# A change to a kernel

A Trainium2 kernel in raw Bass. Each change is traced through the code before it is run; then its result is given, and at the end why.

## The inputs

From the reference program:

~~~python
D_MODEL = 1024
BATCH = 1
SEQ = 256
DEPTH = 2
GRID_W = 64
CTX_LEN = 256
EPS = 1e-6
A_WIDTH = 512
A_CONV = 3
B_HEADS = 4
B_DK = 128
B_DV = 128
B_CONV = 3
B_CHUNK = 64
B_QK = B_HEADS * B_DK
B_VW = B_HEADS * B_DV
IN_EVEN = 3 * A_WIDTH + 2 * B_QK + 2 * B_VW + 4 * B_HEADS
MIX_EVEN = A_WIDTH + B_VW
C_HEADS = 8
C_Q_LORA = 384
C_KV_LORA = 256
C_NOPE = 128
C_ROPE = 64
C_VDIM = 128
C_QBLOCK = 128
IN_ODD = C_Q_LORA + C_KV_LORA + C_ROPE
MIX_ODD = C_HEADS * C_VDIM
ROPE_BASE = 10000.0
P_HEADS = 8
P_NKEYS = 128
P_NEXP = P_NKEYS * P_NKEYS
P_DKEY = 128
P_TOPK = 16
P_BLOCK = 128
N_EVEN = (DEPTH + 1) // 2
N_ODD = DEPTH // 2
kernel_name = 'hybrid_conv_deltanet_mla_peer_dit'
~~~

The reference program's inputs, by name, type and shape:

~~~text
x: float32 [1, 256, 1024]
c: float32 [1, 1024]
ctx: float32 [1, 256, 1024]
c_ctx: float32 [1024]
w_mod: float32 [2, 1024, 6144]
b_mod: float32 [2, 6144]
norm1: float32 [2, 1024]
norm2: float32 [2, 1024]
ev_w_in: float32 [1, 1024, 3600]
ev_a_conv: float32 [1, 3, 512]
ev_qkv_conv: float32 [1, 3, 1536]
ev_a_log: float32 [1, 2, 4]
ev_dt_bias: float32 [1, 2, 4]
ev_o_norm: float32 [1, 128]
ev_w_out: float32 [1, 1024, 1024]
od_w_in: float32 [1, 1024, 704]
od_q_norm: float32 [1, 384]
od_kv_norm: float32 [1, 256]
od_w_uq: float32 [1, 384, 1536]
od_w_ukv: float32 [1, 256, 2048]
od_w_out: float32 [1, 1024, 1024]
p_w_q: float32 [2, 1024, 1024]
p_keys: float32 [2, 8, 2, 128, 64]
p_u: float32 [2, 16384, 1024]
p_v: float32 [2, 16384, 1024]
norm_f: float32 [1024]
~~~

## The kernel

This version passes the check below. Parts that the changes do not touch are left out, as marked.

~~~python
from contextlib import ExitStack
import numpy as np
import concourse.bass as bass
from concourse import mybir
F32 = mybir.dt.float32
U32 = mybir.dt.uint32
ALU = mybir.AluOpType
ACT = mybir.ActivationFunctionType
AX = mybir.AxisListType.X
P = 128
D = 1024
KT = D // P
NTOK = 4
EPS = 1e-6
HB = 4
DK = 128
HC = 8
NOPE, ROPE, VD = 128, 64, 128
QL, KVL = 384, 256
UNITS = 2 * HC
PH = 8
NKEY = 128
TOPK = 16
GRID_W = 64
LEVELS = [1, 2, 4, 8, 16, 32, 64]
IDENT, ONES, LE, GT, GE, LT = range(6)
NCONST = 6
BLOCK_LEVELS = LEVELS[:-1]
NMASK = 2 * len(BLOCK_LEVELS) + 3
RING = 8
GRP = 2
SLOTS = PH * TOPK
NBANK = 8
NBANK_FIRST = 6
NBANK_SUMS = 4
HALF = P // 2
class Order:
    def __init__(self, sem, events):
        self.sem = sem
        self.events = list(events)
        self.at = {e: i + 1 for i, e in enumerate(self.events)}
        assert len(self.at) == len(self.events)
        self.done = 0
    def count(self, event):
        return self.at[event]
    def mark(self, ins, event):
        assert self.events[self.done] == event, (self.events[self.done], event)
        self.done += 1
        ins.then_inc(self.sem, 1)
class Steps:
    def __init__(self, eng, sem):
        self.eng, self.sem, self.n = eng, sem, 0
    def __call__(self, *instructions):
        for ins in instructions:
            ins.then_inc(self.sem, 1)
            self.n += 1
        self.eng.wait_ge(self.sem, self.n)
PART = "part of a stage"
def together(*chains):
    live = list(chains)
    while live:
        for chain in list(live):
            for y in chain:
                if y is not PART:
                    break
                yield PART
            else:
                live.remove(chain)
        yield
def blank(n):
    for _ in range(n):
        yield
SECOND_CHUNK = 8
def both_chunks(chunk, s):
    def later(q):
        yield from blank(SECOND_CHUNK)
# ... lines 77 to 83 stand in the diff
                if y is not PART:
                    break
        if i >= MODS_FROM and n < len(MODS):
# ... lines 87 to 92 stand in the diff
        g.extend(("ht", "m0", t, h) for t in (2 * s, 2 * s + 1) for h in range(2))
        yield
    g.append(("ab", s))
    yield
    for j in range(6):
        yield
        g.append(("pq", s, j))
        if j == 1:
            g.append(("cum", s))
        if j >= 2:
            g.append(("sumsq", s, j - 2))
        yield
    yield
def rest_groups(s, g):
    for b in range(4):
        yield
        g.append(("ga", s, b))
        yield
    for j in range(2):
        yield
        g.append(("bg", s, j))
        yield
    for t in (2 * s, 2 * s + 1):
        yield
        g.append(("z", t))
        yield
def mixer_groups(s, g):
    tiles = (2 * s, 2 * s + 1)
    def chunk(q):
        yield
        for n in ("D", "KK", "QK"):
            g.extend((n, q, d) for d in range(2))
            yield
        g.append(("AT", q))
        yield
        g.extend(("intraT", q, d) for d in range(2))
        yield
        for lv in LEVELS[1:]:
            g.append(("P1", q, lv))
            yield
            g.extend((n, q, lv) for n in (("XBX", "YBY") if lv != LEVELS[-1] else ("XBX",)))
            yield
        for n in ("KS", "vT", "QS", "kT", "vnew", "intraV", "dS"):
            g.extend((n, q, d) for d in range(2))
            yield
    yield from both_chunks(chunk, s)
    g += [("ybT", t) for t in tiles] + [("out0", t, c) for t in tiles for c in range(2)]
    if s == 0:
        g += [("ht", "p0", 0, h) for h in range(2)] + [("q0a",), ("s0", 0, 0)]
        g += [("ht", "p0", 1, h) for h in range(2)] + [("q0b",), ("q0", 0, 2)]
        for h in range(3, PH):
            g += [("q0", 0, h), ("s0", h % 2, (h - 2) // 2)]
        g += [("s0", t, 3) for t in tiles]
    else:
        g += [("ht", "p0", t, h) for t in tiles for h in range(2)]
        for h in range(PH):
            g += [("q0", s, h)] + ([("s0", tiles[h % 2], h // 2 - 1)] if h >= 2 else [])
        g += [("s0", t, 3) for t in tiles]
    yield from blank(N_COLUMNS)
OUT_STEP = HC + 3
TURN_STEP = 13
EARLY_TILES = (0, 1, 2)
AT_STEP = {1: [("v", 3, 0)], 2: [("v", 3, 1)], 3: [("qn", 3, 0)], 4: [("qn", 3, 1)], 5: [("qr", 3)],
           6: [("qrT", 3)], OUT_STEP: [("out1", 2, c) for c in range(2)],
           TURN_STEP: [("ht", "p1", 2, h) for h in range(2)], TURN_STEP + 1: [("q1", 2, 0)],
           TURN_STEP + 2: [("s1", 2, 0, p) for p in range(2)]}
def early_groups(g):
    g.append(("mcol",))
    for t in EARLY_TILES:
        g += [("ht", "m1", t, h) for h in range(2)] + [("lkv", t)] + ([("lq", t)] if t >= 2 else [])
        g += [("ckvT", t)] + ([("cqT", t)] if t >= 2 else [])
        g += [("kn", t, i) for i in range(2)] + [("v", t, c) for c in range(2)]
def attention_groups(g):
    g += [("qr", 2)] + [("qn", 2, i) for i in range(2)] + [("qrT", 2)]
    g += [("ht", "m1", 3, h) for h in range(2)] + [("lkv", 3), ("lq", 3), ("ckvT", 3)]
    g += [("kn", 3, i) for i in range(2)] + [("cqT", 3)]
    for u in range(UNITS + 3):
        g += AT_STEP.get(u, [])
        if u % 2 == 0:
            g += [("sc", v) for v in (u, u + 1) if v < UNITS]
        g += [(n, v) for n, v in (("pT", u - 2), ("oT", u - 3)) if 0 <= v < UNITS]
def late_groups(g):
    pair = lambda t, j: [("q1", t, j)] + [("s1", t, j, p) for p in range(2)]
    g += [("out1", 3, 0)] + pair(2, 1) + [("out1", 3, 1)] + pair(2, 2) + pair(2, 3)
    g += [("ht", "p1", 3, h) for h in range(2)]
    for j in range(4):
        g += pair(3, j)
def group_names():
    first = [("ht", "m0", t, h) for t in (0, 1) for h in range(2)]
    for stages in (qkv_groups(0, first),):
        whole(stages)
    beside(mixer_groups(0, first), rest_groups(0, first))
    for stages in (qkv_groups(1, first), rest_groups(1, first), mixer_groups(1, first)):
        whole(stages)
    second = []
    early_groups(second)
    attention_groups(second)
    late_groups(second)
    return first + second
# ... lines 192 to 198 stand in the diff
def w_in_loads():
    last = {3: ("pq", 0, 1), 4: ("pq", 0, 3), 5: ("pq", 0, 5), 1: ("ga", 0, 3), 2: ("ga", 0, 3),
            0: ("bg", 0, 1), 6: ("z", 1)}
    return [(("w_in", c), last[c]) for c in W_IN_ORDER]
HALF_LOADS = [((3, 0), ("pq", 1, 0)), ((3, 1), ("pq", 1, 1)), ((4, 0), ("pq", 1, 2)), ((4, 1), ("pq", 1, 3)),
              ((5, 0), ("pq", 1, 4)), ((5, 1), ("pq", 1, 5)),
              ((1, 0), ("ga", 1, 1)), ((2, 0), ("ga", 1, 1)), ((1, 1), ("ga", 1, 3)), ((2, 1), ("ga", 1, 3)),
# ... lines 206 to 215 stand in the diff
def build(nc, T, out):
    with ExitStack() as ctx:
        def sb(name, shape, dt=F32):
            return ctx.enter_context(nc.sbuf_tensor(name, shape, dt))
        def sem(name):
            return ctx.enter_context(nc.semaphore(name))
        consts = sb("consts", [P, NCONST * P + NMASK * HALF])
        x = sb("x", [P, NTOK, D])
        wring = sb("wring", [P, 3 * 4096])
        arena = sb("arena", [P, 28672])
        small = sb("small", [P, 1024])
        conv_w = sb("conv_w", [P, 16, 3])
        late = sb("late", [P, 1536])
        straight = sb("straight", [P, D])
        score_left = sb("score_left", [P, 2 * NKEY])
        cand = sb("cand", [P, TOPK * TOPK])
        cand_left = sb("cand_left", [P, TOPK * TOPK])
        onehot = sb("onehot", [P, 2, TOPK, TOPK])
        iota16 = sb("iota16", [P, TOPK])
        top_val = sb("top_val", [P, 2, TOPK])
        top_idx = sb("top_idx", [P, 2, TOPK], U32)
        best = sb("best", [P, TOPK])
        best_pos = sb("best_pos", [P, TOPK], U32)
        pos_ab = sb("pos_ab", [P, 2, TOPK], U32)
        sel_ab = sb("sel_ab", [P, 2, TOPK])
        gate_stat = sb("gate_stat", [P, 3])
        gate_exp = sb("gate_exp", [P, TOPK])
        expert_cur = sb("expert_cur", [P, 2, TOPK], U32)
        gate_cur = sb("gate_cur", [P, 2, TOPK])
        dots = sb("dots", [P, 2, TOPK])
        acts = sb("acts", [P, 2, TOPK])
        coef = sb("coef", [P, 2, TOPK])
        diag = sb("diag", [P, RING, P])
        ps = ctx.enter_context(nc.psum_tensor("ps", [P, 8, 512], F32))
        mods = nc.dram_tensor("mods", (2, 2, 6, D), F32, kind="Internal").ap()
        def const(i):
            return consts[:, i * P:(i + 1) * P]
        def block_mask(i, n):
            return consts[:, NCONST * P + i * HALF:NCONST * P + (i + n) * HALF].rearrange("p (d c) -> p d c", d=n)
        def rows_of(i):
            return slice(i * HALF, (i + 1) * HALF)
        def area(at, *shape, of=None):
            n = int(np.prod(shape))
            flat = arena if of is None else of
            assert at + n <= flat.shape[1]
            a = flat[:, at:at + n]
            if len(shape) == 1:
                return a
            names = "abcd"[:len(shape)]
            return a.rearrange(f"p ({' '.join(names)}) -> p {' '.join(names)}",
                               **{k: s for k, s in zip(names[:-1], shape)})
        mod_row = [straight[:, P * k:P * k + P] for k in range(4)]
        norm_row = [diag[:, k, :] for k in range(4)]
        hT = area(0, KT, 512)
        STREAM = 12288
        hbuf0 = [area(16384, 2, D), area(10240, 2, D, of=wring)]
        def mixer_memory(s):
            flat = arena if s == 0 else wring
            m = {n: area(1024 * i, 2, 512, of=flat) for i, n in enumerate(("lg", "gam", "intra"))}
            m["intraT"] = [area(3072 + 1024 * i, 2, 512, of=flat) for i in range(2)]
            m["Xf"] = [area(1024 * i, 2, 512, of=flat) for i in range(2)]
            m["vn"] = m["intra"]
            work = (16384 if s == 0 else 7936, 5120)
            for i, n in enumerate(("X", "Y", "A", "P1s", "Bm")):
                m[n] = [area(at + 512 * i, 2 * HB, HALF, of=flat) for at in work]
            m["Aoff"] = [area(at + 2560, HB, HALF, of=flat) for at in work]
            shift = STREAM * s
            m["hT0"] = area(24576, KT, 256) if s == 0 else area(8192, KT, 256, of=wring)
            m["squares"] = area(4096, 4, 512) if s == 0 else area(10240, 2, 512, of=wring)
            m["lengths"] = area(6144, 4, 512) if s == 0 else area(11264, 2, 512, of=wring)
            m["cg"] = area(13312, 2, 256) if s == 0 else area(10240, 2, 256, of=wring)
            m["u"] = area(13824, 2, 256) if s == 0 else area(10752, 2, 256, of=wring)
            m["qkv"] = area(8192 + shift, 12, 256)
            m["z"] = area(11264 + shift, 2, 512)
            m["ya"] = area(14336 + shift, 4, 256)
# ... lines 291 to 306 left out
        S = area(27648, 2, 512)
# ... lines 308 to 381 left out
        N_FIRST = GROUPS.index(("ht", "m0", 2, 0))
        product = Order(sem("product_done"), GROUPS)
# ... lines 384 to 391 left out
        mod_done = sem("mod_chunk_done")
# ... lines 393 to 396 left out
        bc_landed = {n: sem("landed_" + "_".join(map(str, n))) for n in bc_names}
# ... lines 398 to 459 left out
        N_ATTENTION = GROUPS.index(("sc", 0))
        N_LATE = GROUPS.index(("out1", 3, 0))
        place_of, uses = {}, [0] * NBANK
        for i, name in enumerate(GROUPS):
# ... lines 464 to 493 left out
        for name, last, slot in LOADS:
            slot_uses[slot] += 1
            load_at[name] = (slot, slot_uses[slot], last_use[slot])
            last_use[slot] = last
        def weight_slot(slot):
            return area(20480, 4096) if slot == 3 else wring[:, slot * 4096:(slot + 1) * 4096]
        def weights(eng, name):
            slot, use, _ = load_at[name]
            eng.wait_ge(w_landed[slot], 16 * use)
            return weight_slot(slot)
        def load_weight(sp, name, src):
            slot, _, before = load_at[name]
            if before is not None and before[0] == "mod":
                sp.wait_ge(mod_done, MODS.index(before[1:]) + 1)
            elif before is not None:
                sp.wait_ge(product.sem, product.count(before))
            k, n = src.shape[1], src.shape[2]
            dst = weight_slot(slot)[:, 0:k * n].rearrange("p (k n) -> p k n", k=k)
            sp.dma_start(dst, src).then_inc(w_landed[slot], 16)
        half_at = [name for name, _ in HALF_LOADS]
        def half_slot(i):
            return wring[:, (i % 4) * 2048:(i % 4 + 1) * 2048]
        def load_half(sp, i):
# ... lines 517 to 519 left out
            else:
                sp.wait_ge(product.sem, product.count((("out0", 1, 1), ("q0", 0, 3))[i // 2]))
            if c == 6:
                src = T["ev_w_in"][512 * half:512 * half + 512, 3072:3584].rearrange("(k p) n -> p k n", p=P)
                dst = half_slot(i).rearrange("p (k n) -> p k n", k=4)
            else:
                src = ktiles(T["ev_w_in"], 512 * c + 256 * half, 512 * c + 256 * half + 256)
                dst = half_slot(i).rearrange("p (k n) -> p k n", k=KT)
            sp.dma_start(dst, src).then_inc(half_landed[i % 4], 16)
        def half_weights(eng, c, half):
            i = half_at.index((c, half))
            eng.wait_ge(half_landed[i % 4], 16 * (i // 4 + 1))
            return half_slot(i)
        def w_in_block(eng, s, c, b):
            if s == 0:
                w = weights(eng, ("w_in", c)).rearrange("p (k n) -> p k n", k=KT)
# ... lines 536 to 538 left out
        def ktiles(w, lo, hi):
            return w.rearrange("(k p) n -> p k n", p=P)[:, :, lo:hi]
# ... lines 541 to 550 left out
        def level_masks(lv):
            return block_mask(1 + 2 * BLOCK_LEVELS.index(lv), 2)
# ... lines 553 to 598 left out
        def norm_take(eng, copy, stage, t, half, slot, dst=None):
            bank = in_bank(eng, ("ht", stage, t, half))
            free_bank(copy((hT if dst is None else dst)[:, 4 * half:4 * half + 4, tok(slot)], bank.rearrange("p (k t) -> p k t", k=4)),
# ... lines 602 to 607 left out
        def modulated_act(act, s, t):
            act.wait_ge(column_taken, N_COLUMNS)
# ... lines 610 to 614 left out
        def modulated_dve(dve, s, t):
            dve.wait_ge(column_taken, N_COLUMNS)
# ... lines 617 to 635 left out
        def mixer_dma(sp, s):
# ... lines 637 to 642 left out
            for c in range(2):
                load_weight(sp, ("w_out0", s, c), ktiles(T["ev_w_out"], c * 512, (c + 1) * 512))
            wait_stored(sp, 5)
            sp.dma_start(m["gate"], mods[0, s, 2].partition_broadcast(P)).then_inc(bc_landed["g0", s], 16)
# ... lines 647 to 649 left out
            sp.dma_start(m["modbc"], mods[0, s, 3:5].partition_broadcast(P)).then_inc(bc_landed["p0", s], 16)
            for c in range(2):
                load_weight(sp, ("w_q0", s, c), ktiles(T["p_w_q"][0], c * 512, (c + 1) * 512))
# ... lines 653 to 658 left out
        def mixer_act(act, s):
# ... lines 660 to 706 left out
            for i, t in enumerate(tiles):
# ... lines 708 to 713 left out
            for i, t in enumerate(tiles):
                free_bank(copy(m["yb"][:, :, tok(i)], heads(in_bank(act, ("ybT", t)))), ("ybT", t))
            yield
            if s == 0:
# ... lines 718 to 725 left out
                for h in range(2, PH):
                    free_bank(copy(m["qT"][:, h, :], in_bank(act, ("q0", s, h))[:, 0:256]), ("q0", s, h))
# ... lines 728 to 735 left out
            for _ in range(WEIGHT_STAGES + 8):
                yield
            for i, t in enumerate(tiles):
# ... lines 739 to 741 left out
            for i, t in enumerate(tiles):
                norm_take(act, copy, "p0", t, 0, i, m["hT"])
                yield
            for _ in range(WEIGHT_STAGES):
                yield
            for h in range(PH):
                free_bank(copy(m["qT"][:, h, :], in_bank(act, ("q0", s, h))[:, 0:256]), ("q0", s, h))
# ... lines 749 to 753 left out
        def mixer_dve(dve, s):
# ... lines 755 to 897 left out
            for i, t in enumerate(tiles):
# ... lines 899 to 910 left out
            if s == 0:
                dve.wait_ge(bc_landed["g0", s], 16)
                dve.wait_ge(bc_landed["p0", s], 16)
                for t in tiles:
                    for c in range(2):
                        residual_half(dve, "out0", "m0", t, c, m["gate"], m["rows"])
# ... lines 917 to 923 left out
            for _ in range(WEIGHT_STAGES):
                yield
            dve.wait_ge(bc_landed["g0", s], 16)
            for t in tiles:
                for c in range(2):
                    yield
                    residual_half(dve, "out0", "m0", t, c, m["gate"], m["rows"])
                    yield
            dve.wait_ge(bc_landed["p0", s], 16)
            for i, t in enumerate(tiles):
# ... lines 934 to 937 left out
            for i, t in enumerate(tiles):
                norm_take(dve, V.tensor_copy, "p0", t, 1, i, m["hT"])
                yield
            for _ in range(WEIGHT_STAGES):
# ... lines 942 to 948 left out
        def accumulate(dst, pairs, first=True, last=True):
            for i, (l, r) in enumerate(pairs):
                ins = nc.tensor.matmul(dst, l, r, start=first and i == 0, stop=last and i == len(pairs) - 1)
            return ins
        def mixer_pe(pe, s):
# ... lines 954 to 981 left out
            def scores(t, j):
                pe.wait_ge(bc_landed["keys0", s], 16)
                bank = out_bank(pe, ("s0", t, j))
                for k in range(2):
                    h = 2 * j + k
                    taken(pe, ("q0", s, h) if s or h >= 2 else ("q0a",) if t == 0 else ("q0b",))
# ... lines 988 to 991 left out
            def first_scores():
                w = [weights(pe, ("w_out0", s, c)).rearrange("p (k n) -> p k n", k=KT) for c in range(2)]
                pe.wait_ge(ya_ready, 2)
                banks = {}
                for t in tiles:
                    for c in range(2):
                        banks[t, c] = out_bank(pe, ("out0", t, c))
# ... lines 999 to 1002 left out
                for t in tiles:
                    taken(pe, ("ybT", t))
                    for c in range(2):
                        product.mark(accumulate(banks[t, c], [(m["yb"][:, k, tok(t)], w[c][:, 4 + k, :])
                                                              for k in range(4)], False, True), ("out0", t, c))
                w = weights(pe, ("w_q0", s, 0)).rearrange("p (k n) -> p k n", k=KT)
# ... lines 1009 to 1019 left out
                for h in range(2, PH):
                    w = weights(pe, ("w_q0", s, h // 4)).rearrange("p (k n) -> p k n", k=KT)
                    bank = out_bank(pe, ("q0", s, h))
                    product.mark(accumulate(bank[:, 0:256], [(w[:, k, (h % 4) * P:(h % 4 + 1) * P], m["hT"][:, k, :])
                                                             for k in range(KT)]), ("q0", s, h))
# ... lines 1025 to 1121 left out
            for i, t in enumerate(tiles):
# ... lines 1123 to 1125 left out
            for _ in range(WEIGHT_STAGES):
                yield
            pe.wait_ge(ya_ready, 2 * s + 2)
            for i, t in enumerate(tiles):
                taken(pe, ("ybT", t))
                for c in range(2):
                    w = weights(pe, ("w_out0", s, c)).rearrange("p (k n) -> p k n", k=KT)
                    bank = out_bank(pe, ("out0", t, c))
# ... lines 1134 to 1138 left out
                    product.mark(last, ("out0", t, c))
# ... lines 1140 to 1142 left out
            for i, t in enumerate(tiles):
                norm_pe(pe, "p0", t, m["hx2"][:, i, :])
                yield
            for _ in range(WEIGHT_STAGES):
# ... lines 1147 to 1150 left out
            for h in range(PH):
                w = weights(pe, ("w_q0", s, h // 4)).rearrange("p (k n) -> p k n", k=KT)
                bank = out_bank(pe, ("q0", s, h))
# ... lines 1154 to 1156 left out
                product.mark(last, ("q0", s, h))
# ... lines 1158 to 1165 left out
        def qkv_pe(pe, s):
            M = nc.tensor.matmul
            h = MEM[s]["hT0"]
            tiles = (2 * s, 2 * s + 1)
            if s:
                yield
                yield
                for i, t in enumerate(tiles):
                    norm_pe(pe, "m0", t, hbuf0[s][:, i, :])
                yield
            for t in tiles:
                for half in range(2):
                    taken(pe, ("ht", "m0", t, half))
            pe.wait_ge(w_ab_landed, 16)
            bank = out_bank(pe, ("ab", s))
            for i in range(2):
                last = accumulate(bank[:, 16 * i:16 * i + 16], [(h[:, k, tok(i)], w_ab[:, k, :]) for k in range(KT)])
            product.mark(last, ("ab", s))
            yield
            for j in range(6):
                bank = out_bank(pe, ("pq", s, j))
                for i in range(2):
                    b = 2 * j + i
                    w = w_in_block(pe, s, 3 + b // 4, b % 4)
                    last = accumulate(bank[:, 256 * i:256 * i + 256], [(w[:, k, :], h[:, k, :]) for k in range(KT)])
                    if i == 0:
                        yield
                product.mark(last, ("pq", s, j))
                if j == 1:
                    pe.wait_ge(sp_dve, 2 * s + 2)
                    bank = out_bank(pe, ("cum", s))
                    for n, masks in enumerate((SUM_TO, SUM_REST)):
                        for d in range(2):
                            at = 16 * n + 8 * d
                            M(bank[:, at:at + 8].rearrange("p (t h) -> p t h", t=2), const(masks[d]),
                              gdec[:, 2 * s:2 * s + 2, 4 * d:4 * d + 4], start=True, stop=True)
                    product.mark(M(bank[:, 32:48], const(ONES), small[:, 152 + 16 * s:168 + 16 * s], start=True, stop=True),
                                 ("cum", s))
                if j >= 2:
                    squares = MEM[s]["squares"]
                    pe.wait_ge(square_ready.sem, square_ready.count((s, j - 2)))
                    bank = out_bank(pe, ("sumsq", s, j - 2))
                    product.mark(M(bank, const(ONES), squares[:, (j - 2) % squares.shape[1], :], start=True, stop=True),
                                 ("sumsq", s, j - 2))
                yield
            yield
        def qkv_act(act, s):
# ... lines 1213 to 1217 left out
            if s:
                act.wait_ge(product.sem, product.count(("q0", 0, 7)))
                for i, t in enumerate((2, 3)):
# ... lines 1221 to 1270 left out
        def qkv_dve(dve, s):
# ... lines 1272 to 1278 left out
            if s:
                yield
                for i, t in enumerate((2, 3)):
# ... lines 1282 to 1330 left out
        def rest_pe(pe, s):
# ... lines 1332 to 1350 left out
            for i in range(2):
                t = 2 * s + i
                bank = out_bank(pe, ("z", t))
                for half in range(2):
                    if s == 0:
                        w = weights(pe, ("w_in", 6))[:, 2048 * half:2048 * half + 2048]
# ... lines 1357 to 1410 left out
                yield
            taps(2)
            yield PART
            gated_input(3)
            yield
            yield
            taps(3)
            yield PART
            for j in range(2):
                two = ya[:, 2 * j:2 * j + 2, :]
                bank = in_bank(dve, ("bg", s, j)).rearrange("p (b n) -> p b n", b=2)
                free_bank(V.tensor_tensor(two, two, bank, ALU.mult), ("bg", s, j))
                taken(dve, ("bg", s, j))
                dve.sem_inc(ya_ready, 1)
                yield
                if j == 0:
                    yield
            yield from blank(3)
        def is_gain(n):
            return (MODS[n][1] // 2) % 3 == 1
        def quarters(row):
            return row.rearrange("(g n) -> g n", g=4)
        def load_mod_rows(pool, n):
            i, c = MODS[n]
            cols = slice((c % 2) * 512, (c % 2) * 512 + 512)
            for s in range(2):
                pool.dma_start(mod_row[n % 4][s:P:32], quarters(T["b_mod"][i, c // 2, cols])).then_inc(
                    row_landed[n % 4], 16)
                if is_gain(n):
                    pool.dma_start(norm_row[n % 4][s:P:32], quarters(T["norms"][i, c // 6, cols])).then_inc(
                        row_landed[n % 4], 16)
        def mod_pe(pe, n):
            w = weights(pe, ("mod",) + MODS[n]).rearrange("p (k g n) -> p k g n", k=KT, g=4)
            if n >= 2:
                pe.wait_ge(mod_taken, n - 1)
                pe.wait_ge(column_taken, min(n - 1, N_COLUMNS))
            for k in range(KT):
                for g in range(4):
                    last = nc.tensor.matmul(ps[32 * g:32 * g + 2, 6 + n % 2, 0:P], sT[:, 2 * k:2 * k + 2],
                                            w[:, k, g, :], start=(k == 0), stop=(k == KT - 1))
            last.then_inc(mod_done, 1)
        def mod_dve(dve, n):
            V = nc.vector
            dve.wait_ge(row_landed[n % 4], 32 * sum(1 + is_gain(m) for m in range(n % 4, n + 1, 4)))
            dve.wait_ge(mod_done, n + 1)
            rows = [(mod_row[n % 4][32 * g:32 * g + 2], 32 * g) for g in range(4)]
            last = [V.tensor_tensor(row, ps[at:at + 2, 6 + n % 2, 0:P], row, ALU.add) for row, at in rows][-1]
            last.then_inc(mod_taken, 1)
            dve.wait_ge(mod_taken, n + 1)
            if is_gain(n):
                dve_step(*[V.scalar_tensor_tensor(out=row, in0=row, scalar=1.0, in1=norm_row[n % 4][at:at + 2],
                                                  op0=ALU.add, op1=ALU.mult) for row, at in rows])
            dve.sem_inc(rows_ready, 1)
        def store_mod_rows(pool, n):
            i, c = MODS[n]
            for s in range(2):
                pool.dma_start(quarters(mods[i, s, c // 2, (c % 2) * 512:(c % 2) * 512 + 512]),
                               mod_row[n % 4][s:P:32]).then_inc(rows_stored[n % 2], 16)
        def column_pe(pe, n):
            pe.wait_ge(rows_ready, n + 1)
            nc.tensor.transpose(ps[:, 6 + n % 2, P:2 * P], mod_row[n], const(IDENT)).then_inc(column_done, 1)
        def column_dve(dve, n):
            dve.wait_ge(column_done, n + 1)
            turned = ps[:, 6 + n % 2, P:2 * P].rearrange("p (g r) -> p g r", g=4)[:, :, 0:2]
            at = 4 * (n % 2)
            nc.vector.tensor_copy(mod_columns[:, n // 2, at:at + 4, :], turned).then_inc(column_taken, 1)
        def first_block(block):
            @block.sync
            def _(sp):
                def load_mod(n):
                    i, c = MODS[n]
                    load_weight(sp, ("mod", i, c), ktiles(T["w_mod"][i], c * 512, (c + 1) * 512))
                sp.dma_start(sTin, T["c_cols"]).then_inc(c_landed, 16)
                sp.dma_start(x[:, 0:2, :], T["ctx"].rearrange("(t p) d -> p t d", p=P)).then_inc(x_landed, 16)
                for n in range(N_COLUMNS):
                    load_mod(n)
# ... lines 1487 to 1495 stand in the diff
            def _(pool):
                nc.gpsimd.memset(eps_col, EPS).then_inc(eps_ready, 1)
                nc.gpsimd.memset(straight[:, 0:4 * P], 0.0).then_inc(rows_zero, 1)
                pool.dma_start(consts[:, :], T["consts"]).then_inc(consts_landed, 16)
                pool.wait_ge(rows_zero, 1)
                for n in range(4):
                    load_mod_rows(pool, n)
                pool.dma_start(iota16[:, :], T["iota16"]).then_inc(consts_landed, 16)
                pool.dma_start(conv_w[:, :, :], T["conv_w"]).then_inc(consts_landed, 16)
                pool.dma_start(alog, T["a_log"].partition_broadcast(P)).then_inc(consts_landed, 16)
                pool.dma_start(dtb, T["dt_bias"].partition_broadcast(P)).then_inc(consts_landed, 16)
                pool.dma_start(ogain, T["o_norm"].partition_broadcast(P)).then_inc(consts_landed, 16)
                for n in range(len(MODS)):
                    pool.wait_ge(rows_ready, n + 1)
                    store_mod_rows(pool, n)
                    if n:
                        wait_stored(pool, n - 1) if n > 1 else pool.wait_ge(rows_stored[0], 32)
                    if n and n + 3 < len(MODS):
                        if n <= N_COLUMNS:
                            pool.wait_ge(column_done, n)
                        load_mod_rows(pool, n + 3)
                wait_stored(pool, len(MODS) - 1)
            @block.scalar
            def _(act):
                act.wait_ge(c_landed, 16)
                nc.scalar.activation(sT, sTin, ACT.Silu).then_inc(silu_c, 1)
                act.wait_ge(eps_ready, 1)
                for t in range(2):
                    norm_act(act, "m0", t, hbuf0[0][:, t, :], (x_landed, 16))
                for t in range(2):
                    modulated_act(act, 0, t)
                act.wait_ge(consts_landed, 6 * 16)
                whole(qkv_act(act, 0))
                beside(mixer_act(act, 0), rest_act(act, 0))
            @block.vector
            def _(dve):
                for t in range(2):
                    norm_scale_dve(dve, t, hbuf0[0][:, t, :])
                for n in range(N_COLUMNS):
                    mod_dve(dve, n)
                    column_dve(dve, n)
# ... lines 1537 to 1543 stand in the diff
                s_ready.done += 1
                beside(mixer_dve(dve, 0), rest_dve(dve, 0), lambda n: mod_dve(dve, n))
            @block.tensor
            def _(pe):
                pe.wait_ge(silu_c, 1)
                mod_pe(pe, 0)
                pe.wait_ge(consts_landed, 6 * 16)
                for t in range(2):
                    norm_pe(pe, "m0", t, hbuf0[0][:, t, :])
                for n in range(1, N_COLUMNS):
# ... lines 1554 to 1560 stand in the diff
            return NBANK_SUMS + 2 * i + c
        def sum_of(i, o):
            return ps[rows_of(o), sum_bank(i, 0):sum_bank(i, 0) + 2, :]
        KEYS_SLOT = 12288 // (2 * D)
        def sums_pool(pool, G, par, k, table):
            pool.wait_ge(slot_free, G * TOPK + k + 1)
            if G == 0 and k == KEYS_SLOT:
                pool.wait_ge(product.sem, product.count(("s0", 1, 3)))
            nc.gpsimd.indirect_dma_start(
                ring[:, k % RING, :], None, table,
                bass.IndirectOffsetOnAxis(ap=expert_cur[:, par, k:k + 1], axis=0),
            ).then_inc(slot_landed[k % RING], 16)
        def sums_of_heads_pool(pool, heads, table):
            for G in heads:
                pool.wait_ge(ranked, G + 1)
                for k in range(TOPK):
                    sums_pool(pool, G, G % 2, k, table)
        def sums_act(act, G, par, j):
            g = slice(j * GRP, (j + 1) * GRP)
            act.wait_ge(dots_ready, G * GROUPS_OF_HEAD + j + 1)
            act_step(nc.scalar.activation(acts[:, par, g], dots[:, par, g], ACT.Gelu))
            act_step(*[nc.scalar.activation(coef[:, par, k:k + 1], acts[:, par, k:k + 1], ACT.Copy,
                                            scale=gate_cur[:, par, k:k + 1])
                       for k in range(j * GRP, (j + 1) * GRP)])
            for k in range(j * GRP, (j + 1) * GRP):
                nc.scalar.activation(diag[:, k % RING, :], const(IDENT), ACT.Copy,
                                     scale=coef[:, par, k:k + 1]).then_inc(diag_ready, 1)
        def gate_exp_act(act, G):
            act.wait_ge(gmax_ready, G + 1)
            nc.scalar.activation(gate_exp[:, :], best[:, :], ACT.Exp, bias=gate_stat[:, 0:1],
                                 accum_out=gate_stat[:, 1:2]).then_inc(gexp_ready, 1)
        def head_act(act, G, par, rank_next, between=lambda: None):
            act.wait_ge(ranked, G + 1)
            for j in range(GROUPS_OF_HEAD):
                if j in STAGE_AT:
                    between()
                sums_act(act, G, par, j)
                if j == 1 and rank_next:
                    gate_exp_act(act, G + 1)
        def tile_summed(eng, T_):
            eng.wait_ge(slot_free, (T_ + 1) * SLOTS + RING)
        def tile_sum_act(act, T_, place):
            tile_summed(act, T_)
            for i in range(2):
                nc.scalar.copy(place.rearrange("p (a b) -> p a b", a=2)[rows_of(i)], sum_of(i, 1 - i)).then_inc(
                    peer_crossed, 1)
        def tile_sum_dve(dve, T_, place):
            tile_summed(dve, T_)
            for i in range(2):
                nc.vector.tensor_copy(straight.rearrange("p (a b) -> p a b", a=2)[rows_of(i)], sum_of(i, i)).then_inc(
                    peer_straight, 1)
            dve.wait_ge(peer_straight, 2 * T_ + 2)
            dve.wait_ge(peer_crossed, 2 * T_ + 2)
            dve_step(nc.vector.tensor_tensor(place, place, straight[:, :], ALU.add))
        def tile_open_pe(pe, T_):
            if T_ == 0:
                sum_banks_taken(pe, uses_first)
                pe.wait_ge(mod_taken, len(MODS))
            elif T_ == NTOK:
                sum_banks_taken(pe, uses)
            else:
                sums_copied(pe, T_ - 1)
        def sums_copied(pe, T_):
            pe.wait_ge(peer_crossed, 2 * T_ + 2)
            pe.wait_ge(peer_straight, 2 * T_ + 2)
        def head_pe(pe, G, between=lambda: None):
            for j in range(GROUPS_OF_HEAD):
                if j in STAGE_AT:
                    between()
                opens = j == 0 and G % PH == 0
                if opens:
                    tile_open_pe(pe, G // PH)
                pe.wait_ge(diag_ready, G * TOPK + GRP * j + GRP)
                for c in range(2):
                    for i in range(2):
                        for s in range(GRP):
                            slot, o = (GRP * j + s) % RING, (i + s) % 2
                            last = nc.tensor.matmul(ps[rows_of(o), sum_bank(i, c), :],
                                                    diag[rows_of(i), slot, rows_of(i)],
                                                    ring[rows_of(i), slot, D + 512 * c:D + 512 * c + 512],
# ... lines 1641 to 1646 left out
        def rank_dve(G, par):
# ... lines 1648 to 1652 left out
            step(*[V.max(top_val[:, p, 0:8], cur) for p, cur, _ in both])
            yield
            step(*[V.max_index(top_idx[:, p, 0:8], top_val[:, p, 0:8], cur) for p, cur, _ in both],
                 *[V.match_replace(left, top_val[:, p, 0:8], cur, -3e38) for p, cur, left in both])
            yield
            step(*[V.max(top_val[:, p, 8:16], left) for p, _, left in both])
            yield
            step(*[V.max_index(top_idx[:, p, 8:16], top_val[:, p, 8:16], left) for p, _, left in both],
# ... lines 1661 to 1699 left out
        def rank_steps(rank, first, last):
            for _ in range(first, last):
                next(rank)
        def head_dve(dve, G, place, rank_next, rank_after, between=lambda starts: None, sum_before=lambda: None):
            for k in range(TOPK):
                slot = k % RING
                dve.wait_ge(slot_landed[slot], (G * (TOPK // RING) + k // RING + 1) * 16)
                ins = nc.vector.tensor_tensor_reduce(
                    out=ring[:, slot, 0:D], in0=ring[:, slot, 0:D], in1=place, scale=1.0, scalar=0.0,
# ... lines 1709 to 1735 left out
        def peer_gate_dma(sp):
            for s in range(2):
                sp.dma_start(peer_gate[:, s, :], mods[0, s, 5].partition_broadcast(P)).then_inc(bc_landed["pg0",], 16)
# ... lines 1739 to 1801 left out
        LATENT_PLACE = {"lkv": (QL, KVL, 0), "lq": (0, QL, 1)}
# ... lines 1803 to 1812 left out
        def rope(dve, dst, src, t, nh, tmp, last_read=None):
# ... lines 1814 to 1818 left out
            ins = [V.tensor_tensor(tmps[i], s4[:, :, :, b, :], cs[c], ALU.mult) for i, (b, c) in enumerate(parts)]
# ... lines 1820 to 1827 left out
        def latent_dve(dve, name, t):
# ... lines 1829 to 1840 left out
            assert lat_ready.events[lat_ready.done] == (name, t)
            lat_ready.done += 1
            dve.sem_inc(lat_ready.sem, 1)
        def turn_latent_pe(pe, name, t):
# ... lines 1845 to 1847 left out
            lo, n, _ = LATENT_PLACE[source]
# ... lines 1849 to 1950 left out
        def sums_and_mixer(block):
            table = T["experts0"]
            @block.sync
            def _(sp):
# ... lines 1955 to 1959 left out
                load_late(sp, "kv1", w_kv1, ktiles(T["od_w_in"], QL, QL + KVL + ROPE))
                load_late(sp, "ukv", w_ukv, ktiles(T["ukv"], 0, HC * (NOPE + VD)))
# ... lines 1962 to 1964 left out
                wait_stored(sp, len(MODS) - 1)
                for s in range(2):
                    sp.dma_start(mod_rows1[16 * s:16 * s + 16], mods[1, s, 0:2].rearrange("v (k p) -> (v k) p", p=P)).then_inc(
                        bc_landed["m1",], 16)
                sp.wait_ge(product.sem, product.count(("ckvT", 1)))
                load_late(sp, "q_1", w_q_1, ktiles(T["od_w_in"], 0, QL))
                sp.wait_ge(product.sem, product.count(("v", 2, 1)))
                sp.dma_start(keys1, T["keys1"]).then_inc(bc_landed["keys1",], 16)
                load_late(sp, "uq_r", w_uq_r, ktiles(T["uq_rope"], 0, HC * ROPE))
                load_late(sp, "uq_n", w_uq_n, ktiles(T["uq_nope"], 0, HC * NOPE))
            @block.gpsimd
            def _(pool):
                sums_of_heads_pool(pool, range(4 * PH), table)
            @block.scalar
            def _(act):
# ... lines 1980 to 1986 left out
            def _(pe):
                between = [weave(in_turn(qkv_pe(pe, 1), rest_pe(pe, 1), mixer_pe(pe, 1))),
# ... lines 1989 to 1992 left out
            def _(dve):
                weaves = [by_part(behind(qkv_dve(dve, 1), rest_dve(dve, 1), mixer_dve(dve, 1))),
# ... lines 1995 to 2005 left out
        def second_block(block):
# ... lines 2007 to 2013 left out
            def _(sp):
                tile_summed(sp, NTOK - 1)
                load_late(sp, "ukv_3", w_ukv_3, ktiles(T["ukv"], 0, HC * (NOPE + VD)))
                sp.wait_ge(product.sem, product.count(("lq", 3)))
                load_late(sp, "q1_0", w_q1[0], ktiles(T["p_w_q"][1], 0, 256))
                sp.wait_ge(product.sem, product.count(("qn", 3, 1)))
                load_late(sp, "out1_0", w_out1[0], ktiles(T["od_w_out"], 0, 512))
                sp.wait_ge(product.sem, product.count(("qr", 3)))
                load_late(sp, "out1_1", w_out1[1], ktiles(T["od_w_out"], 512, 1024))
            @block.gpsimd
            def _(pool):
                pool.wait_ge(x_ready.sem, x_ready.count(("p0", 3)))
                pool.dma_start(shift_p1, mods[1, 1, 3].partition_broadcast(P)).then_inc(bc_landed["p1",], 16)
                pool.dma_start(scale_p1, mods[1, 1, 4].partition_broadcast(P)).then_inc(bc_landed["p1",], 16)
                pool.wait_ge(product.sem, product.count(("qn", 2, 1)))
                pool.dma_start(gate1, mods[1, 1, 2].partition_broadcast(P)).then_inc(bc_landed["g1",], 16)
            @block.scalar
            def _(act):
# ... lines 2032 to 2074 left out
            def _(dve):
                V = nc.vector
                step = dve_step
                def rope_queries(t):
                    rope(dve, qrope, in_bank(dve, ("qr", t)), t, HC, rtmp, ("qr", t))
                    assert qr_ready.events[qr_ready.done] == t
# ... lines 2081 to 2126 left out
            def _(pe):
# ... lines 2128 to 2153 left out
                whole(latent_pe(pe, "lkv", 3))
                whole(latent_pe(pe, "lq", 3))
# ... lines 2156 to 2327 left out
        def last_sums(block):
            tiles, G0 = (2, 3), 4 * PH
            @block.gpsimd
            def _(pool):
# ... lines 2332 to 2334 left out
            def _(act):
# ... lines 2336 to 2340 left out
                for i, t in enumerate(tiles):
                    norm_act(act, "f", t, hfin[:, i, :], (x_ready.sem, x_ready.count(("p1", t))))
            @block.tensor
            def _(pe):
# ... lines 2345 to 2348 left out
            def _(dve):
# ... lines 2350 to 2355 left out
                for i, t in enumerate(tiles):
                    norm_dve(dve, dve_step, "f", t, hfin[:, i, :], gain_f, None)
            @block.sync
            def _(sp):
                sp.wait_ge(product.sem, product.count(("oT", UNITS - 1)))
                load_late(sp, "q1_1", w_q1[1], ktiles(T["p_w_q"][1], 256, 512))
                sp.wait_ge(product.sem, product.count(("out1", 3, 0)))
                load_late(sp, "q1_2", w_q1[2], ktiles(T["p_w_q"][1], 512, 1024))
                sp.wait_ge(product.sem, product.count(("out1", 3, 1)))
                sp.dma_start(peer_gate1, mods[1, 1, 5].partition_broadcast(P)).then_inc(bc_landed["pg1",], 16)
                sp.dma_start(gain_f, T["norm_f"].partition_broadcast(P)).then_inc(bc_landed["nf",], 16)
                for i, t in enumerate(tiles):
# ... lines 2368 to 2370 left out
        with nc.Block() as block:
            for part in (first_block, sums_and_mixer, second_block, last_sums):
                part(block)
def constants():
# ... lines 2375 to 2377 left out
    mats.append(r == c)
# ... lines 2379 to 2390 left out
def kernel(**inputs):
# ... lines 2392 to 2401 left out
    arrays = {
# ... lines 2403 to 2406 left out
        "ev_w_in": a["ev_w_in"][0],
# ... lines 2408 to 2419 left out
    feed, T = {}, {}
    for name, v in arrays.items():
        feed[f"in_{name}"] = np.ascontiguousarray(v)
        T[name] = nc.dram_tensor(f"in_{name}", v.shape, F32, kind="ExternalInput").ap()
# ... lines 2424 to 2427 left out
~~~

## The check

Each version is built for the chip and then run in the instruction-level simulator with its race detector on. The run must end, and the outputs must be finite and agree with the reference within bounds. A version can fail by a data race, a semaphore race, a deadlock, NaN or inf, wrong values, a read of memory that it has not written, or a refusal by the build. The simulator fills memory that was never written with NaN and refuses most reads of bytes that still belong to an earlier tile.

## Change 1, to the kernel above

~~~diff
--- before.py
+++ after.py
@@ -77,7 +77,7 @@
         yield from chunk(q)
     return together(chunk(2 * s), later(2 * s + 1))
 def beside(main, rest, part=lambda n: None):
-    n = N_COLUMNS
+    n = N_COLUMNS + len(MODS_EARLY)
     for i, _ in enumerate(y for y in main if y is not PART):
         for _ in range(2):
             for y in rest:
@@ -87,6 +87,10 @@
             part(n)
             n += 1
     assert n == len(MODS)
+def with_mods(main, part):
+    for i, _ in enumerate(main):
+        if i in MODS_EARLY:
+            part(N_COLUMNS + MODS_EARLY.index(i))
 def qkv_groups(s, g):
     if s:
         yield from blank(2)
@@ -192,7 +196,10 @@
 MODS = [(i, c) for i in range(2) for c in range(12)]
 N_COLUMNS = 4
 MODS_FROM = 8
+MODS_EARLY = (2, 4, 5, 6, 8, 9, 10, 12)
 W_IN_ORDER = (3, 4, 5, 1, 2, 0, 6)
+FIRST_LOADS = [(3, 0), (4, 1), ("mod", 2), ("mod", 3), ("mod", 2), (5, 0), ("mod", 3), ("mod", 2), (1, 1), ("mod", 3),
+               ("mod", 2), (2, 0), ("mod", 3), (0, 2), (6, 3)]
 def whole(stages):
     for _ in stages:
         pass
@@ -206,10 +213,19 @@
               ((0, 0), ("bg", 1, 0)), ((0, 1), ("bg", 1, 1)), ((6, 0), ("z", 3)), ((6, 1), ("z", 3))]
 def weight_loads():
     mods = [(("mod", i, c), ("mod", i, c)) for i, c in MODS]
-    loads = mods[:N_COLUMNS] + w_in_loads() + mods[N_COLUMNS:]
-    loads += [(("w_out0", 0, c), ("out0", 1, c)) for c in range(2)]
-    loads += [(("w_q0", 0, c), ("q0", 0, 4 * c + 3)) for c in range(2)]
-    loads = [(n, last, i % 4) for i, (n, last) in enumerate(loads)]
+    last_of, n = dict(w_in_loads()), N_COLUMNS
+    loads = [(*mod, i) for i, mod in enumerate(mods[:N_COLUMNS])]
+    for what, slot in FIRST_LOADS:
+        if what == "mod":
+            loads.append((*mods[n], slot))
+            n += 1
+        else:
+            loads.append((("w_in", what), last_of["w_in", what], slot))
+    assert n == N_COLUMNS + len(MODS_EARLY)
+    others = mods[n:]
+    others += [(("w_out0", 0, c), ("out0", 1, c)) for c in range(2)]
+    others += [(("w_q0", 0, c), ("q0", 0, 4 * c + 3)) for c in range(2)]
+    loads += [(name, last, (1, 0, 2, 3, 1, 3, 0, 2, 3, 1, 0, 2, 3, 0, 1, 2)[i]) for i, (name, last) in enumerate(others)]
     loads += [(("w_out0", 1, c), ("out0", 3, c), c) for c in range(2)]
     loads += [(("w_q0", 1, c), ("q0", 1, 4 * c + 3), c) for c in range(2)]
     return loads
@@ -1487,9 +1503,14 @@
                 sp.dma_start(w_ab, ktiles(T["ev_w_in"], 3584, 3600)).then_inc(w_ab_landed, 16)
                 sp.wait_ge(x_landed, 16)
                 sp.dma_start(x[:, 2:4, :], T["x"].rearrange("(t p) d -> p t d", p=P)).then_inc(x_landed, 16)
-                for c in W_IN_ORDER:
-                    load_weight(sp, ("w_in", c), ktiles(T["ev_w_in"], c * 512, (c + 1) * 512))
-                for n in range(N_COLUMNS, len(MODS)):
+                n = N_COLUMNS
+                for what, _ in FIRST_LOADS:
+                    if what == "mod":
+                        load_mod(n)
+                        n += 1
+                    else:
+                        load_weight(sp, ("w_in", what), ktiles(T["ev_w_in"], what * 512, (what + 1) * 512))
+                for n in range(N_COLUMNS + len(MODS_EARLY), len(MODS)):
                     load_mod(n)
                 mixer_dma(sp, 0)
             @block.gpsimd
@@ -1537,7 +1558,7 @@
                 for t in range(2):
                     modulated_dve(dve, 0, t)
                 dve.wait_ge(consts_landed, 6 * 16)
-                whole(qkv_dve(dve, 0))
+                with_mods(qkv_dve(dve, 0), lambda n: mod_dve(dve, n))
                 dve.sem_inc(slot_free, RING)
                 dve_step(nc.vector.memset(S[:, :, :], 0.0))
                 dve.sem_inc(s_ready.sem, 1)
@@ -1554,7 +1575,7 @@
                     mod_pe(pe, n)
                     column_pe(pe, n - 1)
                 column_pe(pe, N_COLUMNS - 1)
-                whole(qkv_pe(pe, 0))
+                with_mods(qkv_pe(pe, 0), lambda n: mod_pe(pe, n))
                 beside(mixer_pe(pe, 0), rest_pe(pe, 0), lambda n: mod_pe(pe, n))
         GROUPS_OF_HEAD = TOPK // GRP
         def sum_bank(i, c):
~~~

### Trace

**Step 1. Hunks in order.**
- `beside`: the counter `n` starts at `N_COLUMNS + len(MODS_EARLY)` = 12, not 4.
- `with_mods`: new. It walks every yield of `main`, PART included, and calls `part` at the indices in `MODS_EARLY`.
- Constants: `MODS_EARLY` (8 indices) and `FIRST_LOADS` (15 entries).
- `weight_loads`: new order and slots. Touches weight slots 0–3 and `w_landed`.
- Sync queue: issues loads in the new order.
- Vector and tensor queues: `qkv_dve(dve, 0)` and `qkv_pe(pe, 0)` run under `with_mods`, which moves mods 4–11 into qkv. Touches banks 6–7, `mod_done`, `mod_taken`, `rows_ready`, `mod_row`, `norm_row`.

**Step 2. Counts and names.** `FIRST_LOADS` holds seven w_in entries (3, 4, 5, 1, 2, 0, 6) and eight "mod" entries, so `assert n == N_COLUMNS + len(MODS_EARLY)` gives 12 == 12. `others` has 12 mods plus 4 weights, 16 entries against a 16-entry slot tuple. `W_IN_ORDER` is still read by `w_in_loads`. `MODS_EARLY` sits beside `N_COLUMNS`, which `beside` already read when called. Names and lengths close.

**Step 3. Does `w_landed` order match the issue order?** LOADS order is mods 0–3, `FIRST_LOADS`, mods 12–23, then `w_out0`, `w_q0`. The sync queue issues mods 0–3, the same `FIRST_LOADS` loop, `range(12, 24)`, then `mixer_dma`, which loads `w_out0` before `w_q0`. A load into a slot waits for the last consumer of the previous one, and that consumer waited for `16 * use`, so two loads never share a slot's semaphore in flight. Per-slot counts agree.

**Step 4. PE positions.** For s = 0, `qkv_pe` yields once after `ab` (index 0). Then j yields at 2j+1 (mid) and 2j+2 (end), and a last yield has index 13. The order is therefore pq0, mod4 (2), pq1 and cum, mod5 (4), half of pq2, mod6 (5), pq2, mod7 (6), pq3, mod8 (8), half of pq4, mod9 (9), pq4, mod10 (10), pq5, mod11 (12). All eight are called.

**Step 5. Can the in-order sync queue block ahead of something PE needs?** Run it:
- w_in3 to slot 0 waits mod_done ≥ 1; w_in4 to slot 1 waits ≥ 2; mod4 to slot 2 waits ≥ 3; mod5 to slot 3 waits ≥ 4.
- mod6 to slot 2 waits mod4 (≥ 5), which PE runs after pq0 on w_in3.
- w_in5 to slot 0 waits ("pq",0,1), which needs w_in3 and, by the PE order, mod4, both issued.
- mod7 to slot 3 waits mod5 (≥ 6); mod8 to slot 2 waits mod6 (≥ 7).
- w_in1 to slot 1 waits ("pq",0,3), which lies before mod8 on PE and needs only w_in4 and mods up to 7, all issued.
- mod9 to slot 3 waits mod7; mod10 to slot 2 waits mod8.
- w_in2 to slot 0 waits ("pq",0,5). Before it PE needs w_in5, mod9 and mod10, all issued; mod11 comes after pq5.
- mod11 to slot 3 waits mod9 (≥ 10); w_in0 to slot 2 waits mod10; w_in6 to slot 3 waits mod11.

No wait points forward.

**Step 6. The tail.** mod12 (slot 1) follows w_in1, last read at ga(0,3); mod13 (0) follows w_in2, the same; mod14 (2) follows w_in0, bg(0,1); mod15 (3) follows w_in6, z(1). After that 16→12, 17→15, 18→13, 19→14, 20→17, 21→16, 22→18, 23→19. `w_out0` takes slots 3 and 0 behind mods 20 and 22; `w_q0` takes 1 and 2 behind 21 and 23. In `beside`, mods start at main index 8, after 18 rest steps; `rest_groups` has 16 yields, so ga, bg and z precede mod12 if `rest_pe` matches it. Twelve mods take indices 8–19, fewer than the 20 stages of the earlier version, so `assert n == len(MODS)` is met earlier.

**Step 7. Do the late slots disagree with the half loads?** Halves 0–1 (wring 0–4096) wait ("out0",1,1), halves 2–3 (4096–8192) wait ("q0",0,3). `w_out0` c = 1 sits in slot 0 and `w_q0` c = 0 in slot 1. In the old numbering the index was 31–34, giving 3, 0, 1, 2, the same four. `hbuf0[1]` in slot 2 is guarded by `product.count(("q0", 0, 7))`.

**Step 8. Is slot 3 free during qkv?** It is arena 20480–24576. `hT0` is 24576–26624, `hbuf0[0]` ends at 18432, `lengths` at 8192, `qkv` at 11264, and mixer work ends at 16384+2816 = 19200. Formerly w_in1 was loaded there after mod3, during qkv. Lines 291–306 are left out, but the occupied range does not grow.

**Step 9. PSUM.** Mod n writes rows 32g, 32g+1 of bank 6+n%2. Products of the first part use `NBANK_FIRST = 6`, banks 0–5. mod4 into bank 6 waits mod_taken ≥ 3 and column_taken ≥ 3, so the vector reads of mod2 and column 2 are over. mod5 waits 4 and 4, covering bank 7. mod6 waits mod_taken ≥ 5. The four groups lie in different quadrants; the Trainium skill's PSUM page says a starting matmul clears bits only in the bank and quadrants it writes, so they do not erase one another. No collision.

**Step 10. Row ring.** mod_dve(4) needs the second landing of row 0. Pool issues it at its n = 1, after rows_ready ≥ 2, the waited store of row 0 and `column_done` ≥ 1. Row 7 comes at n = 4, after mod_dve(4) and column_done ≥ 4. Each later row n+3 needs only rows_ready n+1, so mod_dve(n+3) depends backwards. `mod_row` was already loaded this early before, and so were `norm_row[2]` and `norm_row[3]`; `norm_row[0]` and `norm_row[1]` are now loaded earlier than before, but they lie in `diag`, which otherwise only the later sums use.

**Step 11. Vector and PE together.** PE's mod n needs vector's mod n−2: mod6 (index 5) needs mod4 (index 2), mod7 (6) mod5 (4), mod10 (10) mod8 (8), mod11 (12) mod9 (9). A lead of two or three stages exists if vector stages track PE stages. In reverse, vector's mod5 waits for PE past `cum`, which waits `sp_dve` ≥ 2, and vector's mod8 waits for PE past sumsq 1, which waits `square_ready`. A cycle would need `qkv_dve` to reach index 4 before its `sp_dve` increment, index 8 before its part of square 1, or index 12 before square 3. `with_mods` counts PART yields, so many PARTs would pull vector's mods earlier; fewer than 13 yields would skip mod11. Lines 1272–1330 are left out; this cannot be settled, and the printed lines show no cycle.

**Step 12. Neighbours on the vector queue.** mod_dve waits `mod_taken` n+1 before its gain op, and `dve_step` waits its own count before `sem_inc(rows_ready, 1)`. Inserted at yields, it adds ops and waits and removes none.

**Step 13. Weighing.** Slots, counts, banks and row buffers close. The riskiest new access is the mod load into slots 2 and 3 between w_in loads, closed by `sp.wait_ge(mod_done, MODS.index(before[1:]) + 1)`. The remaining risk is a deadlock from vector yield positions in unprinted lines. The forecast is a pass, with deadlock the likeliest alternative.

Verdict before the run: it passes the check (chance of passing: 80 in 100).

### Result

The version passed the check. It also gave the right result on a Trainium2 chip.

## Why change 1 passed

A near version failed with a data race:

~~~text
RaceCondition: Single-core race (core 0)
WRITE(arena) without proper synchronization with prior op WRITE(arena) that updates w_landed3 to 160, but this WRITE only waited on w_landed3 >= 144. The prior op is SDMA packets on HWDGE queue of SP (qSPDynamicHW) engines 0,1,2,3,4,5,6,7,8,9,10,11,12,13,14,15 (#40 on engine 0).
Prior Instruction I-129 :  SP DMACopy wait:S[mod_chunk_done]>=24 out=[dt.float32@arena_set+20480:[[28672, 128], [512, 8], [1, 512]]] in=[dt.float32@in_p_w_q_set+512:[[1024, 128], [131072, 8], [1, 512]]] queue=qSPDynamicHW mode=Copy oob_is_err=True cce_op=AluOpType.bypass single_packet=False ant_dge_precooked=True  update:S[w_landed3]+=16
[cut]
~~~

From that version to this one:

~~~diff
--- before.py
+++ after.py
@@ -226,5 +226,5 @@
     others += [(("w_out0", 0, c), ("out0", 1, c)) for c in range(2)]
     others += [(("w_q0", 0, c), ("q0", 0, 4 * c + 3)) for c in range(2)]
-    loads += [(name, last, (1, 0, 2, 3)[i % 4]) for i, (name, last) in enumerate(others)]
+    loads += [(name, last, (1, 0, 2, 3, 1, 3, 0, 2, 3, 1, 0, 2, 3, 0, 1, 2)[i]) for i, (name, last) in enumerate(others)]
     loads += [(("w_out0", 1, c), ("out0", 3, c), c) for c in range(2)]
     loads += [(("w_q0", 1, c), ("q0", 1, 4 * c + 3), c) for c in range(2)]
~~~

The easiest break is where the last weight loads sit. Slot 3 is not in `wring`: `weight_slot` returns `area(20480, 4096)` of the arena, which other data use later; `m["qkv"]` of the second half, for example, starts at 8192 + 12288 = 20480.

The tuple's last four entries, `3, 0, 1, 2`, put `w_out0` in slots 3 and 0 and `w_q0` in slots 1 and 2. The old `i % 4` gave the same: 4 + 7 + 20 = 31 loads came first, and 31 to 34 modulo 4 is 3, 0, 1, 2. Slot 3 is thus last read by the `out0` products, before any `w_q0` product.

The near version's `(1, 0, 2, 3)[i % 4]` gave 1, 0, 2, 3, so the second `w_q0` half went to slot 3. The message shows that load: source `in_p_w_q_set+512`, destination `arena_set+20480`, tenth landing on `w_landed3` (160), waiting for all 24 mods. Another arena write was ordered only behind landing nine (144). The message does not name that writer; likely it reuses the region once `w_out0` would have been finished with. The rule, from the message, is that a write to bytes that an earlier DMA writes must be ordered after that DMA's completion, which here the wait for 144 did not show.

The trace in hindsight. Step 7 decided it: "the same four" slots, 3, 0, 1, 2, is the fact that separates this version from the near one. It was set against the half loads in `wring`, however, not against later writes to slot 3's arena region, where the near version raced; step 8 examined that region only during qkv. False: step 10, "needs only rows_ready n+1"; the pool queue also waits `wait_stored(pool, n - 1)` before that load. Step 11's list of what a cycle "would need" is incomplete: on PE, mod7 (index 6) also lies behind sumsq 0 and mod10 (index 10) behind sumsq 2, so index 6 before the vector part of square 0, or index 10 before that of square 2, belongs in it too. The other recounted numbers hold. Step 11 rested on left-out vector lines, and the pass settles that the simulator meets no deadlock there; step 6's "if `rest_pe` matches it" and step 8's unseen layout raised no fault either. The chip run gave the right result.

To carry over. When a change reorders loads over weight slots, check the last load in each slot, above all a slot carved from shared memory: later writers of those bytes must be ordered behind that load, not behind the one before it.
